# A change to a kernel

A Trainium2 kernel in raw Bass. Each change is traced through the code before it is run; then its result is given, and at the end why.

## The inputs

From the reference program:

~~~python
D_MODEL = 1024
BATCH = 1
SEQ = 512
DEPTH = 2
HEAD_DIM = 64
FOX_HEADS = 6
DIFF_HEADS = 4
DIFF_QK_DIM = 32
DIFF_V_DIM = 64
DSA_HEADS = 6
DSA_KV_DIM = 64
IDX_HEADS = 4
IDX_DIM = 64
DSA_TOPK = 256
ROPE_THETA = 500000.0
ROPE_FRACTION = 4
Q_BLOCK = 128
NORM_EPS = 1e-6
FFN_HIDDEN = -(-8 * D_MODEL // (3 * 256)) * 256
MIX_WIDTH = FOX_HEADS * HEAD_DIM + DIFF_HEADS * DIFF_V_DIM + DSA_HEADS * HEAD_DIM
SPLIT_SIZES = (
    FOX_HEADS * HEAD_DIM,
    FOX_HEADS * HEAD_DIM,
    FOX_HEADS * HEAD_DIM,
    FOX_HEADS,
    DIFF_HEADS * 2 * DIFF_QK_DIM,
    DIFF_HEADS * 2 * DIFF_QK_DIM,
    DIFF_HEADS * DIFF_V_DIM,
    DSA_HEADS * HEAD_DIM,
    DSA_KV_DIM,
    DSA_KV_DIM,
    IDX_HEADS * IDX_DIM,
    IDX_DIM,
    IDX_HEADS,
)
IN_WIDTH = sum(SPLIT_SIZES)
GRID_W = 64
CTX_LEN = 256
ROPE_THETA_2 = 10000.0
A_HEADS = 8
A_KV_HEADS = 2
A_WINDOW = 128
A_BLOCK = 128
B_HEADS = 8
B_Q_LORA = 384
B_KV_LORA = 256
B_NOPE = 64
B_ROPE = 32
B_V = 64
B_BLOCK = 128
def setup_inputs(seed=0):
    out = dict(first_inputs(seed))
    for name, value in second_inputs(seed + 1).items():
        if name != "x":
            out[name + "_2"] = value
    return out
def setup_inputs(seed=0):
    import zlib
    import numpy as np
    out = dict(_drawn_inputs(seed))
    spreads = {}
    factors = {'attn_norm': 4.018,
     'fox_qn': 8.0,
     'fox_kn': 8.0,
     'diff_qn': 8.0,
     'diff_kn': 8.0,
     'diff_lk1': 4.837,
     'diff_lq2': 2.741,
     'diff_subln': 8.0,
     'dsa_qn': 8.0,
     'dsa_kn': 8.0,
     'ffn_norm': 4.813,
     'ctx_2': 3.185,
     'ada_b_2': 8.0,
     'norm_g_2': 8.0,
     'a_sink_2': 8.0,
     'b_q_norm_g_2': 8.0,
     'b_w_uq_2': 5.306,
     'b_kv_norm_g_2': 8.0,
     'c_rpb_2': 8.0}
    for name, (base, spread) in spreads.items():
        noise = np.random.default_rng([zlib.crc32(name.encode()), seed]).standard_normal(out[name].shape)
        drawn = base * np.exp(spread * noise) if base else spread * noise
        out[name] = __import__('jax').numpy.asarray(drawn.astype(out[name].dtype))
    for name, factor in factors.items():
        out[name] = (out[name] * factor).astype(out[name].dtype)
    return out
~~~

## The kernel

This version passes the check below. Parts that the changes do not touch are left out, as marked.

~~~python
from contextlib import ExitStack
import numpy as np
import concourse.bass as bass
from concourse import mybir
F32 = mybir.dt.float32
F32R = mybir.dt.float32r
ALU = mybir.AluOpType
ACT = mybir.ActivationFunctionType
AX = mybir.AxisListType
ds = bass.ds
P = 128
DM = 1024
KD = DM // P
S = 512
CTX = 256
# ... lines 16 to 18 left out
NEG = -1e30
TAKEN = -3e38
NT = S // P
NC = CTX // P
NA = NT + NC
# ... lines 24 to 39 left out
BH, BN, BR = 8, 64, 32
# ... lines 41 to 58 left out
CONST_W = _n
def shape_tables():
# ... lines 61 to 70 left out
    before, after, free = np.where(j >= i, 0, NEG), np.where(j <= i, 0, NEG), np.zeros((P, P))
# ... lines 72 to 100 left out
    def at(self, counts, i):
        b = Base(self)
        for k, v in counts.items():
            b[k] = self[k] + i * v
        return b
# ... lines 106 to 108 left out
    def then_inc(self, *a):
        return self
class Chain:
    def __init__(self, sem):
        self.sem, self.n = sem, 1
    def step(self, ins):
        self.n = self.n + 1
        return ins.then_inc(self.sem, 1)
# ... lines 117 to 129 left out
def build_program(nc, I, consts, out):
    ctx = ExitStack()
    with ctx:
        BASE, END = 16512, 229344
        off = [BASE]
        def at(name, shape, dt, offset):
            size = int(np.prod(shape[1:])) * 4
            assert offset + size <= END, (name, offset + size)
            return nc.alloc_sbuf_tensor_at(name, shape, dt, offset=offset)
# ... lines 139 to 161 left out
        R = X0 + KD * S * 4
        xc_t = at("xc_t", [P, KD, CTX], F32, R)
        R2 = R + KD * CTX * 4
# ... lines 165 to 167 left out
        PJ_END = R + 32768 + 44192
# ... lines 169 to 172 left out
        ada_w = at("ada_w", [P, KD, 640], F32, PJ_END)
# ... lines 174 to 188 left out
        h2_hi = at("h2_hi", [P, KD, ALL], F32R, R2)
        h2_lo = at("h2_lo", [P, KD, ALL], F32R, R2 + 24576)
        B1 = R2 + 49152
        qkv_a = at("qkv_a", [P, NA, 800], F32, B1)
        k_rope = qkv_a[:, :, 768:800]
        latent = at("latent", [P, 5, ALL], F32, B1 + 19200)
        z_out = at("z_out", [P, 2, ALL], F32, B1 + 34560)
        lat_hi = at("lat_hi", [P, 5, ALL], F32R, R2)
# ... lines 197 to 203 stand in the diff
        z_in = at("z_in", [P, 2, ALL], F32, R2 + 24576)
        o_gated = at("o_gated", [P, 2, ALL], F32, R2 + 24576 + 6144)
        q_c = at("q_c", [P, NT, DM], F32, B1)
        k_c = at("k_c", [P, NA, DM], F32, B1 + 16384)
        v_c = at("v_c", [P, NA, DM], F32, B1 + 40960)
        zc_out = at("zc_out", [P, 2, S], F32, B1 + 65536)
        bias_c = at("bias_c", [P, 2, 16, 64], F32, R2 + 16384)
        oc_hi = at("oc_hi", [P, KD, S], F32R, B1)
        oc_lo = at("oc_lo", [P, KD, S], F32R, B1 + 16384)
        o_tok3 = at("o_tok3", [P, NT, DM], F32, R2)
        vecs = at("vecs", [125, P], F32, R + 19000 - 19000 % 32)
        pad_rows = at("pad_rows", [CH, 16, 128], F32, R + 20000)
        class Scratch:
            def __init__(self, tag, staged_at, rest, blocks=12, width=96):
                self.staged = [at(f"staged{tag}{i}", [P, blocks, width], F32, staged_at[i]) for i in range(2)]
                self.qk_parts = [at(f"qk_parts{tag}{i}", [P, 12 * P], F32R, rest + 6144 * i) for i in range(2)]
                self.k_low = [at(f"k_low{tag}{i}", [64, 6 * P], F32R, W0 + 40960 + 3072 * i) for i in range(2)]
                self.qk_t = [at(f"qk_t{tag}{i}", [P, 12 * P], F32, rest + 6144 * i) for i in range(2)]
                self.probs = [at(f"probs{tag}{i}", [P, 6 * P], F32, rest + 12288 + 3072 * i) for i in range(2)]
                self.probs_t = [at(f"probs_t{tag}{i}", [P, 6 * P], F32, rest + 18432 + 3072 * i) for i in range(2)]
# ... lines 224 to 226 left out
        scratch2 = Scratch("2", [SPARE, B1 + 62208], R2 + 24576, 12, 96)
        scratch2w = Scratch("2w", [SPARE, B1 + 62208], R2 + 24576, 12, 128)
        scratch3 = Scratch("3", [SPARE, B1 + 65536], R2 + 24576, 10, 128)
        ps = ctx.enter_context(nc.psum_tensor("ps", [P, 8, 512], F32))
        class NormScratch:
            def __init__(self, tag, base):
                self.sq = at(f"nsq{tag}", [P, 2, ALL], F32, base)
                self.root = at(f"nroot{tag}", [P, ALL], F32, base + 6144)
                self.inv = at(f"ninv{tag}", [P, ALL], F32, base + 9216)
                self.full = at(f"nfull{tag}", [P, 2, ALL], F32, base + 12288)
        ns1 = NormScratch("1", R + 32768)
        ns2 = NormScratch("2", B1)
        ns3 = NormScratch("3", B1 + 40704)
        z_dram = nc.dram_tensor("z_scratch", [P, KD, ALL], F32).ap()
        pad_dram = nc.dram_tensor("bias_scratch", [CH, 16, 128], F32).ap()
        sems = {}
        def semaphore(name):
            sems[name] = ctx.enter_context(nc.semaphore(name))
            return sems[name]
        class Signals:
            pass
        sig = Signals()
        sig.consts = semaphore("consts")
        sig.pad_done = semaphore("pad_done")
        sig.pad_store = semaphore("pad_store")
        sig.out_stored = semaphore("out_stored")
        sig.w_high_done = semaphore("w_high_done")
        sig.w_low_done = semaphore("w_low_done")
        sig.w_used = semaphore("w_used")
        sig.bank_done = semaphore("bank_done")
        sig.evac_act = semaphore("evac_act")
        sig.evac_vec = semaphore("evac_vec")
        sig.sq_ready = semaphore("sq_ready")
        sig.sum_step = semaphore("sum_step")
        sig.root_ready = semaphore("root_ready")
        sig.inv_ready = semaphore("inv_ready")
        sig.full_ready = semaphore("full_ready")
        sig.part_high = semaphore("part_high")
        sig.part_low = semaphore("part_low")
        sig.ctx_part = semaphore("ctx_part")
        sig.staged_ready = semaphore("staged_ready")
        sig.qk_bank = semaphore("qk_bank")
        sig.qk_ready = semaphore("qk_ready")
        sig.qk_low = semaphore("qk_low")
        sig.scores_ready = semaphore("scores_ready")
        sig.max_ready = semaphore("max_ready")
        sig.probs_ready = semaphore("probs_ready")
        sig.probs_turned = semaphore("probs_turned")
        sig.turned_ready = semaphore("turned_ready")
        sig.sum_inverse = semaphore("sum_inverse")
        sig.o_ready = semaphore("o_ready")
        sig.o_done = semaphore("o_done")
        sig.prep_act = semaphore("prep_act")
        sig.prep_vec = semaphore("prep_vec")
        sig.prep_pe = semaphore("prep_pe")
        sig.turn_bank = semaphore("turn_bank")
        sig.turn_full = semaphore("turn_full")
        sig.turn_high = semaphore("turn_high")
        sig.turn_low = semaphore("turn_low")
        sig.z_store0 = semaphore("z_store0")
        sig.z_store1 = semaphore("z_store1")
        sig.z_load0 = semaphore("z_load0")
        sig.z_load1 = semaphore("z_load1")
        sig.silu_ready = semaphore("silu_ready")
        sig.prod_ready = semaphore("prod_ready")
        sig.bias_load0 = semaphore("bias_load0")
        sig.bias_load1 = semaphore("bias_load1")
        sig.bias_masked = semaphore("bias_masked")
        sig.pool_prep = semaphore("pool_prep")
# ... lines 296 to 301 stand in the diff
        sig.cond_ready = semaphore("cond_ready")
        sig.x_turned = semaphore("x_turned")
        sig.x_copied = semaphore("x_copied")
        sig.idx_turned = semaphore("idx_turned")
        sig.idx_copied = semaphore("idx_copied")
        sig.idx_scores = semaphore("idx_scores")
        sig.idx_relu = semaphore("idx_relu")
        sig.idx_used = semaphore("idx_used")
        sig.combined = semaphore("combined")
        names = list(sems)
        landed = [ctx.enter_context(nc.semaphore(f"w_landed{i}")) for i in range(2)]
        vec_chain, act_chain, pool_chain, pe_chain, sp_chain = (
            ctx.enter_context(nc.semaphore(n)) for n in ("vec_steps", "act_steps", "pool_steps", "pe_steps", "sp_steps"))
# ... lines 315 to 336 left out
        def three(e, dst, wh, wl, hh, hl, stationary, start, stop):
            for a, (w, h) in enumerate(((wh, hh), (wh, hl), (wl, hh))):
                lhs, rhs = (w, h) if stationary == "w" else (h, w)
                mm = e.matmul(dst, lhs, rhs, start=start and a == 0, stop=stop and a == 2)
            return mm
# ... lines 342 to 347 stand in the diff
        class Product(Stage):
            def __init__(self, mode, src, groups, kts, width, hi, lo, evac, tokens=S, loop=0, k_at=0, tiles=None,
                         next_size=2048, paced=False):
                self.paced = paced
                self.mode, self.src, self.groups, self.kts, self.width = mode, src, groups, kts, width
                self.hi, self.lo, self.tokens, self.loop, self.evac, self.k_at = hi, lo, tokens, loop, evac, k_at
                self.tiles = (tiles or tokens // P) if mode == "tok" else width // P
                self.spill = mode == "feat" and tokens > S
                self.banks = list(range(self.tiles)) + ([4 + m for m in range(self.tiles)] if self.spill else [])
                self.all_banks = len(self.banks)
                self.pieces = len(kts)
                self.next_size, self.first_size = next_size, kts[0] * width
                self.per = {"piece": self.pieces, "pair": 0, "w_high_done": self.pieces, "w_low_done": self.pieces,
                            "w_used": self.pieces, "bank_done": self.all_banks - 1}
                self.per.update(evac.counts(self))
                self.counts = {k: v * groups for k, v in self.per.items()}
                if self.pieces % 2 == 0:
                    self.per["pair"] = self.pieces // 2
                self.counts["pair"] = self.pieces * groups // 2
                assert self.pieces * groups % 2 == 0 and (self.pieces % 2 == 0 or loop == 0)
# ... lines 368 to 374 left out
            def chunk(self, e, start, k, m):
                if self.paced and m == 0:
                    e.wait_ge(sig.part_low, start["part_low"] - KD + k + 1)
# ... lines 378 to 380 left out
            def between(self, e, B, i, cut, ch):
# ... lines 382 to 422 left out
            def tensor(self, e, B, L, ch):
                start = B
                def body(e, B, i, odd):
                    k0 = self.k_at
                    for j, nk in enumerate(self.kts):
# ... lines 428 to 431 left out
                        for n, (b, m, t0, nt) in enumerate(self.order()):
                            if first and not (isinstance(i, int) and i == 0):
                                name, k = self.evac.taken(self, b)
                                e.wait_ge(sems[name], B[name] + k - self.per[name])
# ... lines 436 to 452 left out
                self.each(e, B, ch, body)
        class InProduct(Product):
            TILES = 24
# ... lines 456 to 462 stand in the diff
                return self.share if not isinstance(i, int) else min(self.share, self.TILES - i * self.share)
            def sync(self, e, B, L, ch):
                def body(e, B, i, odd):
                    at_k = 0
                    for j, nk in enumerate(self.kts):
                        load_piece(e, B, j + odd, self.src(L, i, at_k, nk), nk, self.width)
# ... lines 469 to 481 stand in the diff
                        acc, w, c = ada_acc[:, v, 0:n], ada_w[:, k, 0:n], cond[:, k, v:v + 1]
                        if k == 0:
                            ins = e.tensor_scalar(acc, w, c, None, ALU.mult)
                        else:
# ... lines 486 to 495 stand in the diff
                for m in range(self.mod_tiles(i)):
                    for v in range(2):
                        mm = e.matmul(ps[:, 5, 2 * m + v:2 * m + v + 1], ada_acc[:, v, m * P:(m + 1) * P], ones[:, 0:1],
                                      start=True, stop=True)
                mm.then_inc(sig.ada_done, 1)
            def more_vector(self, e, B, L, i):
                n = self.mod_tiles(i)
                e.wait_ge(sig.ada_done, B["ada_done"] + 1)
                alone(e)
                at = L * self.TILES + i * self.share
                e.tensor_tensor(mod[:].rearrange("p l k v -> p (l k) v")[:, ds(at, n), :],
                                ps[:, 5, 0:2 * n].rearrange("p (k v) -> p k v", v=2),
                                cols[:, ds(at + VEC_AT["ada_b_2"], n)].unsqueeze(2).to_broadcast([P, n, 2]), ALU.add).then_inc(sig.ada_taken, 1)
# ... lines 509 to 518 left out
        class CopyOut(Evac):
            def __init__(self, dst, scale=1.0):
                self.dst, self.scale = dst, scale
# ... lines 522 to 526 left out
            def share(self, e, B, L, st, i, mine):
                for n, (b, m, t0, nt) in enumerate(st.order()):
# ... lines 529 to 535 left out
                    elif self.scale != 1.0:
# ... lines 537 to 543 left out
        class AddOut(Evac):
            def __init__(self, gate=None):
                self.gate = gate
# ... lines 547 to 561 left out
        class SiluOut(Evac):
            def __init__(self, k0, buf):
                self.k0, self.buf = k0, buf
# ... lines 565 to 568 left out
            def scalar(self, e, B, L, st, i, ch):
                n = 0
                for m in range(st.tiles):
                    par = m % 2
                    e.wait_ge(sems[f"z_store{par}"], B[f"z_store{par}"] + 16 * (m // 2))
# ... lines 574 to 580 left out
                    e.dma_start(z_dram[:, self.k0 + i * 4 + m, 0:st.tokens], self.buf[:, par, 0:st.tokens]).then_inc(sems[f"z_store{par}"], 16)
        class KeysIn(Product):
            def __init__(self, *args, **kw):
                super().__init__(*args, **kw)
                self.counts["side_landed"] = 16 * self.pieces
            def sync(self, e, B, L, ch):
                w = I["ab_in_w_2"][0]
                for j in range(2):
                    e.wait_ge(sig.w_low_done, B["piece"] + j + 1)
                    dst = w_raw[j][:, 0:4 * 288].rearrange("p (k c) -> p k c", k=4)
                    e.dma_start(dst[:, :, 256:288], by_k(w, 4 * j, 4, slice(KR, KR + 32))).then_inc(sig.side_landed, 16)
                    e.wait_ge(sig.side_landed, B["side_landed"] + 16 * (j + 1))
                    e.dma_start(dst[:, :, 0:256], by_k(w, 4 * j, 4, slice(KA, KA + 256))).then_inc(landed[j], 16)
        class GateUp(Product):
            def __init__(self, hi, lo, evac, loop):
                super().__init__("feat", None, FFG, [4, 4], 512, hi, lo, evac, loop=loop, paced=True)
                self.per["bank_done"] = 2
                self.counts["bank_done"] = 2 * FFG
# ... lines 599 to 605 left out
            def tensor(self, e, B, L, ch):
                start = B
                def body(e, B, i, odd):
                    for j in range(2):
                        need_piece(e, B, j)
                        wh, wl = (w[j][:, :].rearrange("p (k c) -> p k c", k=KD) for w in (w_high, w_low))
                        for m in range(2):
                            b = 2 * j + m
                            if not (isinstance(i, int) and i == 0):
                                name, k = self.evac.taken(self, b)
                                e.wait_ge(sems[name], B[name] + k - self.per[name])
# ... lines 617 to 624 left out
        class GatedOut(Evac):
# ... lines 626 to 634 left out
            def scalar(self, e, B, L, st, i, ch):
                for m in range(2):
                    self.need(e, B, st, m)
                    e.wait_ge(sig.part_low, B["part_low"])
# ... lines 639 to 642 left out
            def vector(self, e, B, L, st, i, ch):
# ... lines 644 to 647 left out
                for m in range(2):
                    e.wait_ge(sig.part_high, B["part_high"] + m + 1)
                    e.tensor_tensor(act_lo[:, ds(i * 2 + m, 1), :], gated[:, m:m + 1, :],
                                        act_hi[:, ds(i * 2 + m, 1), :].bitcast(F32), ALU.subtract).then_inc(sig.part_low, 1)
        class WideProduct(Product):
            def __init__(self, src, kts, hi, lo, evac, loop_pairs=0, next_size=2048):
                self.mode, self.src, self.kts, self.hi, self.lo, self.evac = "feat", src, kts, hi, lo, evac
                self.tiles, self.spill, self.tokens, self.width, self.all_banks = KD, False, S, DM, KD
                self.paced = False
                self.pieces, self.loop_pairs, self.next_size, self.groups = len(kts), loop_pairs, next_size, 1
                self.counts = {"piece": self.pieces, "pair": self.pieces // 2, "w_high_done": self.pieces,
                               "w_low_done": self.pieces, "w_used": self.pieces, "bank_done": KD - 1}
                self.counts.update(evac.counts(self))
                self.per = self.counts
                self.first_size = kts[0] * DM
                assert self.pieces % 2 == 0
# ... lines 664 to 722 left out
        class Norm(Stage):
            def __init__(self, ns, chunks, spans, hi, lo, mean_over, k_at=0):
                self.ns, self.chunks, self.spans, self.hi, self.lo, self.n, self.k_at = ns, chunks, spans, hi, lo, mean_over, k_at
                c, s = len(chunks), len(spans)
                self.counts = {"sq_ready": c, "sum_step": c, "root_ready": 1, "inv_ready": 1, "full_ready": c,
                               "part_high": c, "part_low": c}
            def scalar(self, e, B, L, ch):
                ns = self.ns
                for n, k in enumerate(self.chunks):
                    if n >= 2:
                        e.wait_ge(sig.sum_step, B["sum_step"] + n - 1)
                    for si, (src, nt, t0, gain, shift) in enumerate(self.spans):
                        ins = e.activation(ns.sq[:, n % 2, t0:t0 + nt], src[:, k, :] if src.shape[1] > 1 else src[:, 0, :], ACT.Square)
                    ins.then_inc(sig.sq_ready, 1)
                e.wait_ge(sig.sum_step, B["sum_step"] + len(self.chunks))
                for si, (src, nt, t0, gain, shift) in enumerate(self.spans):
                    ins = e.activation(ns.root[:, t0:t0 + nt], ps[:, si, 0:nt], ACT.Sqrt, scale=1.0 / self.n, bias=eps_col[:, 0:1])
                ins.then_inc(sig.root_ready, 1)
                T = sum(s[1] for s in self.spans)
                for n, k in enumerate(self.chunks):
                    e.wait_ge(sig.full_ready, B["full_ready"] + n + 1)
# ... lines 744 to 751 left out
            def vector(self, e, B, L, ch):
# ... lines 753 to 755 left out
                e.reciprocal(ns.inv[:, 0:T], ns.root[:, 0:T]).then_inc(sig.inv_ready, 1)
                e.wait_ge(sig.inv_ready, B["inv_ready"] + 1)
                def full(n):
                    k = self.chunks[n]
                    if n >= 2:
                        e.wait_ge(sig.part_low, B["part_low"] + n - 1)
                    for src, nt, t0, gain, shift in self.spans:
                        ins = e.scalar_tensor_tensor(out=ns.full[:, n % 2, t0:t0 + nt], in0=src[:, k, :], scalar=gain(L, k),
# ... lines 764 to 766 left out
                    if self.spans[0][4]:
                        ch.wait(e)
                        for src, nt, t0, gain, shift in self.spans:
                            ins = e.tensor_scalar(ns.full[:, n % 2, t0:t0 + nt], ns.full[:, n % 2, t0:t0 + nt],
                                                  shift(L, k), None, ALU.add)
                    ins.then_inc(sig.full_ready, 1)
                full(0)
                for n in range(len(self.chunks)):
# ... lines 775 to 777 left out
                    e.tensor_tensor(self.lo[:, self.k_at + n, 0:T], ns.full[:, n % 2, 0:T],
                                        self.hi[:, self.k_at + n, 0:T].bitcast(F32), ALU.subtract).then_inc(sig.part_low, 1)
        def backwards(a):
            return a.rearrange("p (r c) -> p r c", c=64)[:, :, ::-1]
        class Attention(Stage):
            def __init__(self, sc, width, nq, nk, tiles, runs, stage, value, store, scale, sink_of=None, bias=False, side=None, copies=1, ahead=1):
                self.sc, self.width, self.nq, self.nk, self.tiles, self.runs = sc, width, nq, nk, tiles, runs
                self.stage, self.value, self.store, self.scale, self.sink_of, self.bias = stage, value, store, scale, sink_of, bias
                self.ahead, self.depth = ahead, 4 if ahead == 2 else 2
                self.side, self.copies, self.rows = side, copies, copies * width
                self.turned = "qk_ready" if copies == 1 else "qk_low"
                self.blocks = nq + nk
                self.chunks = [(a, min(a + 4, self.blocks)) for a in range(0, self.blocks, 4)]
                self.turns = [[(a, min(a + 4, len(t[1]))) for a in range(0, len(t[1]), 4)] for t in tiles]
                self.nturn = sum(len(t) for t in self.turns)
                T = len(tiles)
                self.per = {"staged_ready": 2, "qk_bank": 2 * len(self.chunks), "qk_ready": 2 * len(self.chunks),
                            "scores_ready": 2 * T, "max_ready": 2 * T, "probs_ready": 2 * T,
                            "probs_turned": 2 * self.nturn, "turned_ready": 2 * self.nturn, "o_ready": 2 * T, "o_done": 2 * T,
                            "sum_inverse": 2 * T}
                if copies > 1:
                    self.per["qk_low"] = self.per["qk_ready"]
                if bias:
                    self.per.update({"bias_load0": 32, "bias_load1": 32, "bias_masked": 2})
                self.npairs = sum(n for _, n, _ in runs)
                self.counts = {k: v * self.npairs for k, v in self.per.items()}
# ... lines 804 to 826 left out
            def gpsimd(self, e, B, L, ch):
                nch, T = len(self.chunks), len(self.tiles)
                def body(e, B, h, extra, last):
                    for par in range(2):
                        e.wait_ge(sig.qk_bank, B["qk_bank"] + (par - 1) * nch)
                        alone(e)
                        ins = self.stage(e, self.sc.staged[par], h + par, extra, par)
# ... lines 834 to 964 left out
            def vector(self, e, B, L, ch):
                sc, T, w, nch = self.sc, len(self.tiles), self.width, len(self.chunks)
                def cut_qk(e, B, par, c):
                    a, b = self.chunks[c]
                    parts = sc.qk_parts[par % 2]
# ... lines 970 to 982 left out
                    for x, (low, full, high) in enumerate(cuts):
# ... lines 984 to 986 left out
                        ins = e.tensor_tensor(low, full, high.bitcast(F32), ALU.subtract)
# ... lines 988 to 1052 left out
        class TurnOut(Stage):
            def __init__(self, o_tok, nt, hi, lo, gate, reverse=False):
                self.reverse = reverse
                self.o_tok, self.nt, self.hi, self.lo, self.gate = o_tok, nt, hi, lo, gate
                self.T = nt * P
                self.counts = {"turn_bank": KD, "turn_full": KD if gate else 0, "turn_high": KD, "turn_low": KD}
                if gate:
                    self.counts.update({"z_load0": 16 * KD // 2, "z_load1": 16 * KD // 2})
# ... lines 1061 to 1087 left out
            def vector(self, e, B, L, ch):
                def full(k):
                    e.wait_ge(sig.turn_bank, B["turn_bank"] + k + 1)
                    e.wait_ge(sems[f"z_load{k % 2}"], B[f"z_load{k % 2}"] + 16 * (k // 2 + 1))
# ... lines 1092 to 1097 left out
                    e.tensor_tensor(o, s, z, ALU.mult).then_inc(sig.turn_full, 1)
# ... lines 1099 to 1113 left out
        class Start(Stage):
            counts = {"consts": 16 * LOADS, "x_turned": 9, "x_copied": 9, "cond_ready": 2, "pool_prep": 2, "pad_store": 16,
                      "pad_done": 16, "w_high_done": 1, "w_low_done": 1, "evac_vec": 8, "evac_act": 8, "silu_ready": 2, "prod_ready": 2, "prep_vec": 1}
            def sync(self, e, B, L, ch):
                e.dma_start(con[:], consts).then_inc(sig.consts, 16)
                e.dma_start(x_rows[:, 0:NT, :], I["x"][0].rearrange("(t p) d -> p t d", p=P)).then_inc(sig.consts, 16)
                for name, w in VEC_ROWS:
                    src = I[name]
                    flat = src.rearrange("a b -> (a b)") if len(src.shape) == 2 else src
                    e.dma_start(vecs[VEC_AT[name]:VEC_AT[name] + w, :], flat.rearrange("(k p) -> k p", p=P)).then_inc(sig.consts, 16)
                for name, w in ROWS:
                    lo, hi = ROW_AT[name]
                    src = bass.AP(I[name].tensor, 0, [[0, P], [w, DEPTH], [1, w]])
                    e.dma_start(rows[:, :, lo:hi], src).then_inc(sig.consts, 16)
                e.dma_start(sink[:], bass.AP(I["a_sink_2"].tensor, 0, [[0, P], [1, 8]])).then_inc(sig.consts, 16)
                e.wait_ge(sig.pool_prep, B["pool_prep"] + 2)
                e.dma_start(pad_rows[:, 0:15, 48:79], I["c_rpb_2"][0]).then_inc(sig.pad_done, 16)
                e.wait_ge(sig.pad_done, B["pad_done"] + 16)
                e.dma_start(pad_dram, pad_rows[:]).then_inc(sig.pad_store, 16)
# ... lines 1133 to 1135 left out
            def tensor(self, e, B, L, ch):
                e.wait_ge(sig.consts, B["consts"] + 16 * LOADS)
# ... lines 1138 to 1145 left out
            def vector(self, e, B, L, ch):
                e.sem_inc(sig.evac_vec, 8)
                e.sem_inc(sig.prod_ready, 2)
                e.memset(eps_col[:], EPS).then_inc(sig.prep_vec, 1)
                e.wait_ge(sig.consts, B["consts"] + 16 * LOADS)
# ... lines 1151 to 1181 left out
        SQ_AT = {FQ: 0, DQ: 768, SQ_: 1280}
        def sl(a, n, w=24):
            return small[:, a:a + w]
        class Heads(Stage):
            counts = {"prep_act": 6, "prep_vec": 6, "prep_pe": 1}
            def scalar(self, e, B, L, ch):
                for t in range(NT):
                    for c, h, w, _ in NORMS:
                        ins = e.activation(squares[:, t, SQ_AT[c]:SQ_AT[c] + h * w], proj[:, t, c:c + h * w], ACT.Square)
                        if c != SQ_:
                            ch.step(ins)
                    ins.then_inc(sig.prep_act, 1)
                e.wait_ge(sig.prep_vec, B["prep_vec"] + 1)
# ... lines 1195 to 1198 left out
                e.wait_ge(sig.prep_vec, B["prep_vec"] + 2)
                ss, rt = (small[:, a:a + 140].rearrange("p (t g) -> p t g", t=NT) for a in (0, 140))
                for c, h, w, g in NORMS:
                    ins = e.activation(rt[:, :, g:g + h], ss[:, :, g:g + h], ACT.Sqrt, scale=1.0 / w, bias=eps_col[:, 0:1])
                    if c != SQ_:
                        ch.step(ins)
                ins.then_inc(sig.prep_act, 1)
            def vector(self, e, B, L, ch):
# ... lines 1207 to 1218 left out
                e.scalar_tensor_tensor(out=az, in0=zf, scalar=-1.0, in1=zf, op0=ALU.mult, op1=ALU.max).then_inc(sig.prep_vec, 1)
                e.wait_ge(sig.prep_act, B["prep_act"] + NT)
                ss, inv = (small[:, a:a + 140].rearrange("p (t g) -> p t g", t=NT) for a in (0, 280))
                for c, h, w, g in NORMS:
                    s4 = squares[:, :, SQ_AT[c]:SQ_AT[c] + h * w].rearrange("p t (h w) -> p t h w", h=h)
                    ins = e.reduce_sum(ss[:, :, g:g + h], s4, AX.X)
                    if c != SQ_:
                        ch.step(ins)
                ins.then_inc(sig.prep_vec, 1)
                e.wait_ge(sig.prep_act, B["prep_act"] + NT + 1)
                ch.wait(e)
                e.tensor_tensor(lf, mn, lg, ALU.subtract).then_inc(sig.prep_vec, 1)
# ... lines 1231 to 1248 left out
                for c, h, w in ((DQ, 16, 32), (SQ_, 7, 64), (IQ, 5, 64)):
                    half = w // 8
                    x = proj[:, :, c:c + h * w].rearrange("p t (h w) -> p t h w", h=h)
                    cs, sn = (bc(cst(f"{f}{w}").rearrange("p (t d) -> p t d", t=NT).unsqueeze(2), [P, NT, h, half]) for f in ("cos", "sin"))
                    tmps = [rope_tmp[:, n, 0:NT * h * half].rearrange("p (t h d) -> p t h d", t=NT, h=h) for n in range(4)]
# ... lines 1254 to 1256 left out
                e.tensor_copy(gate_cols[:, 0, :, :, 0], cum).then_inc(sig.prep_vec, 1)
                ch.step(e.tensor_scalar(gate_cols[:, 1, :, :, 1], cum, -1.0, None, ALU.mult))
                e.memset(gate_cols[:, 0, :, :, 1], 1.0).then_inc(sig.prep_vec, 1)
                e.memset(gate_cols[:, 1, :, :, 0], 1.0).then_inc(sig.prep_vec, 1)
            def tensor(self, e, B, L, ch):
                e.wait_ge(sig.prep_vec, B["prep_vec"] + 3)
# ... lines 1263 to 1331 left out
        class Combine(Stage):
            counts = {"prep_act": 1, "prep_vec": 1, "combined": 1}
            def vector(self, e, B, L, ch):
# ... lines 1335 to 1342 left out
                e.reduce_sum(small[:, 0:16].rearrange("p (t v) -> p t v", t=NT),
                                 rope_tmp[:, :, 0:256].rearrange("p t (v d) -> p t v d", v=4), AX.X).then_inc(sig.prep_vec, 1)
# ... lines 1345 to 1351 left out
                e.tensor_tensor(d4, d4, bc(rows_l[:, lo:hi].unsqueeze(1).unsqueeze(1), [P, NT, 4, 64]), ALU.mult).then_inc(sig.combined, 1)
            def scalar(self, e, B, L, ch):
                e.wait_ge(sig.prep_vec, B["prep_vec"] + 1)
                e.activation(small[:, 16:32], small[:, 0:16], ACT.Sqrt, scale=1.0 / 64, bias=eps_col[:, 0:1]).then_inc(sig.prep_act, 1)
        class ContextIn(Stage):
            counts = {"ctx_part": 16, "x_turned": KD, "x_copied": KD}
            def scalar(self, e, B, L, ch):
                e.dma_start(x_rows[:, 0:NC, :], I["ctx_2"][0].rearrange("(t p) d -> p t d", p=P)).then_inc(sig.ctx_part, 16)
# ... lines 1360 to 1369 left out
        class ModGain(Stage):
            counts = {"mod_ready": 1}
            def vector(self, e, B, L, ch):
                a = VEC_AT["norm_g_2"]
                m = mod[:, :, KD:2 * KD, :]
                g = cols[:, a:a + 16].rearrange("p (l k) -> p l k", l=DEPTH).unsqueeze(3)
# ... lines 1376 to 1392 stand in the diff
                super().__init__(ns, list(range(KD)), [(x_t, S, 0, lambda L, k: cols[:, g + k:g + k + 1], None)], None, None, DM)
                self.counts = {"sq_ready": KD, "sum_step": KD, "root_ready": 1, "inv_ready": 1, "full_ready": KD,
                               "x_turned": NT, "x_copied": NT, "out_stored": 16 * NT}
# ... lines 1396 to 1402 left out
            def vector(self, e, B, L, ch):
                ns = self.ns
                e.wait_ge(sig.root_ready, B["root_ready"] + 1)
                e.reciprocal(ns.inv[:, 0:S], ns.root[:, 0:S]).then_inc(sig.inv_ready, 1)
                e.wait_ge(sig.inv_ready, B["inv_ready"] + 1)
                for k in range(KD):
                    e.scalar_tensor_tensor(out=x_t[:, k, :], in0=x_t[:, k, :], scalar=self.spans[0][3](0, k),
                                               in1=ns.inv[:, 0:S], op0=ALU.mult, op1=ALU.mult).then_inc(sig.full_ready, 1)
# ... lines 1411 to 1413 left out
            def tensor(self, e, B, L, ch):
                Norm.tensor(self, e, B, L, ch)
                e.wait_ge(sig.full_ready, B["full_ready"] + KD)
# ... lines 1417 to 1420 left out
            def sync(self, e, B, L, ch):
                for t in range(NT):
                    e.wait_ge(sig.x_copied, B["x_copied"] + t + 1)
                    e.dma_start(out[0, t * P:(t + 1) * P, :], x_rows[:, t, :]).then_inc(sig.out_stored, 16)
                e.wait_ge(sig.out_stored, B["out_stored"] + 16 * NT)
        def by_k(w, k0, nk, cols_, l=None):
            w = w if l is None else w[ds(l, 1)].rearrange("a k c -> (a k) c")
            return w[k0 * P:(k0 + nk) * P, cols_].rearrange("(k p) c -> p k c", p=P)
        def down_rows(L, k, nk):
            w = I["w_down"][ds(L, 1), ds(k * P, nk * P), :]
# ... lines 1431 to 1487 left out
        def from_in(mode, c0, width, evac, w="ab_in_w_2", **kw):
            return Product(mode, lambda L, g, k0, nk: by_k(I[w][0], k0, nk, ds(g * width + c0, width)), kw.pop("groups", 1), [4, 4],
# ... lines 1490 to 1506 left out
        def bias_source(h, half):
            return pad_windows[ds(h, 1), :, 1 - half:15 - half, :].rearrange("h u r c -> (h u) r c")
        window = Attention(scratch2w, 64, NA, NA, window_tiles, [(0, 2, 0), (4, 2, 1)],
                           lambda e, st, h, kv, par: [e.tensor_copy(*side_by_side(st, 0, 6, 2, qkv_a[:, :, ds(h * 64, 64)])),
                                                      e.tensor_copy(*side_by_side(st, 6, 12, 2, qkv_a[:, :, 512 + 64 * kv:576 + 64 * kv]))],
                           lambda h, par, kt, kv: qkv_a[:, kt, 640 + 64 * kv:704 + 64 * kv],
                           lambda h, par, t, kv: o_tok2[:, t, ds(h * 64 + par * 64, 64)], HD ** -0.5,
                           sink_of=lambda h: ds(h, 1), copies=2)
        mla = Attention(scratch2, 96, NA, NA, latent_tiles, [(0, BH // 2, 0)],
                        lambda e, st, h, x, par: [e.tensor_copy(st[:, 0:6, 0:96], q_b[:, :, ds(h * 96, 96)]),
                                                  e.tensor_copy(st[:, 6:12, 0:64], kv_b[:, :, ds(h * 128, 64)]),
                                                  e.tensor_copy(st[:, 6:12, 64:96], k_rope[:])],
# ... lines 1519 to 1527 left out
        block_two = [
            ContextIn(), ModGain(),
# ... lines 1530 to 1535 stand in the diff
            from_in("feat", ZB, 512, SiluOut(4, z_out), tokens=ALL),
            Norm(ns3, [0, 1, 2], latent_spans(), lat_hi, lat_lo, QL),
# ... lines 1538 to 1546 stand in the diff
            Norm(ns2, list(range(KD)), mod_spans(1), h2_hi, h2_lo, DM),
            from_in("tok", 0, 512, CopyOut(lambda i, m, t0: q_c[:, m, ds(i * 512, 512)], HD ** -0.5), w="c_in_w_2", groups=2, paced=True),
            from_in("tok", DM, 512, CopyOut(lambda i, m, t0: k_c[:, m, ds(i * 512, 512)]), w="c_in_w_2", groups=2, tokens=ALL),
# ... lines 1550 to 1553 left out
            WideProduct(lambda L, k, nk: by_k(I["c_out_w_2"][0], k, nk, slice(0, DM)), [2] * 4, oc_hi, oc_lo, AddOut(1)),
# ... lines 1555 to 1567 left out
        def enter(e, B, before, but=()):
            for n in sorted({n for s in before for n, v in s.counts.items() if v and n not in STREAM + but}):
                e.wait_ge(sems[n], B[n])
        def run(e, engine, ch, barrier=True):
            for n in SIGNALS[engine]:
                e.sem_inc(sems[n], HEAD_START if n in PIPELINED else 1)
# ... lines 1574 to 1576 left out
            def play(e, B, L, stages, before):
                for s in stages:
                    f, used = METHODS[engine](s)
                    if used:
                        if barrier and before:
                            paced = engine == "tensor" and s.paced
                            enter(e, B, before, ("part_high", "part_low", "full_ready") if paced else ())
                            ch.wait(e)
# ... lines 1585 to 1591 stand in the diff
            B.add(layer_counts, DEPTH)
            play(e, B, 0, block_two, [layer_one[-1]])
        def method(name, pick):
# ... lines 1595 to 1598 left out
        METHODS = {"sync": method("sync", lambda s: s.sync), "scalar": method("scalar", lambda s: s.scalar),
                   "vector": method("vector", lambda s: s.vector), "tensor": method("tensor", lambda s: s.tensor),
                   "gpsimd": method("gpsimd", lambda s: s.gpsimd)}
        PIPELINED = ("qk_bank", "scores_ready", "max_ready", "probs_ready", "probs_turned", "turned_ready", "o_ready", "o_done")
        HEAD_START = 16
        SIGNALS = {
# ... lines 1605 to 1611 stand in the diff
            "gpsimd": ["staged_ready", "bias_masked", "pool_prep"],
        }
        assert sorted(sum(SIGNALS.values(), [])) == sorted(n for n in names if not n.startswith(("w_", "bias_load")))
# ... lines 1615 to 1632 left out
INPUTS = ["x", "attn_norm", "w_in", "fox_fb", "fox_qn", "fox_kn", "diff_qn", "diff_kn", "diff_lq1", "diff_lk1", "diff_lq2",
          "diff_lk2", "diff_subln", "dsa_qn", "dsa_kn", "w_out", "ffn_norm", "w_gate_up", "w_down", "c_2", "ctx_2",
          "c_ctx_2", "ada_w_2", "ada_b_2", "norm_g_2", "ab_in_w_2", "ab_out_w_2", "a_sink_2", "b_q_norm_g_2",
          "b_w_uq_2", "b_kv_norm_g_2", "b_w_ukv_2", "c_in_w_2", "c_out_w_2", "c_rpb_2", "final_g_2"]
def kernel(**inputs):
# ... lines 1638 to 1646 left out
    consts = nc.dram_tensor("tables", (P, CONST_W), F32, kind="ExternalInput").ap()
    out = nc.dram_tensor("out", (1, S, DM), F32, kind="ExternalOutput").ap()
    build_program(nc, aps, consts, out)
    r = run_bass_kernel_spmd(nc, [arrays], core_ids=[0])
    return r.results[0]["out"]
~~~

## The check

Each version is built for the chip and then run in the instruction-level simulator with its race detector on. The run must end, and the outputs must be finite and agree with the reference within bounds. A version can fail by a data race, a semaphore race, a deadlock, NaN or inf, wrong values, a read of memory that it has not written, or a refusal by the build. The simulator fills memory that was never written with NaN and refuses most reads of bytes that still belong to an earlier tile.

## Change 1, to the kernel above

~~~diff
--- before.py
+++ after.py
@@ -197,7 +197,8 @@
         lat_lo = at("lat_lo", [P, 5, ALL], F32R, R2 + 15360)
         q_b = at("q_b", [P, NA, 768], F32, B1 + 19200)
         kv_b = at("kv_b", [P, NA, 1024], F32, B1 + 19200 + 18432)
-        rope2 = at("rope2", [P, 4, NT, 320], F32, R2 + 24576)
+        rope_a = at("rope_a", [P, 4, NT, 320], F32, B1 + 40704)
+        rope_b = at("rope_b", [P, 4, NT, 128], F32, R2 + 32768)
         o_tok2 = at("o_tok2", [P, NA, DM], F32, R2)
         o2_hi = at("o2_hi", [P, KD, ALL], F32R, B1)
         o2_lo = at("o2_lo", [P, KD, ALL], F32R, B1 + 24576)
@@ -296,6 +297,7 @@
         sig.mod_ready = semaphore("mod_ready")
         sig.side_landed = semaphore("side_landed")
         sig.ada_landed = semaphore("ada_landed")
+        sig.ada_half = semaphore("ada_half")
         sig.ada_added = semaphore("ada_added")
         sig.ada_done = semaphore("ada_done")
         sig.ada_taken = semaphore("ada_taken")
@@ -342,6 +344,7 @@
         class Stage:
             counts = {}
             paced = False
+            aside = False
             def sync(self, e, B, L, ch):
                 pass
             scalar = vector = gpsimd = tensor = sync
@@ -456,7 +459,7 @@
             def __init__(self, *args, **kw):
                 super().__init__(*args, **kw)
                 self.share = -(-self.TILES // self.groups)
-                more = {"ada_landed": 16, "ada_added": 2, "ada_done": 1, "ada_taken": 1}
+                more = {"ada_landed": 32, "ada_half": 1, "ada_added": 2, "ada_done": 1, "ada_taken": 1}
                 self.per.update(more)
                 self.counts.update({k: v * self.groups for k, v in more.items()})
             def mod_tiles(self, i):
@@ -469,13 +472,15 @@
                         at_k += nk
                     n = self.mod_tiles(i)
                     e.wait_ge(sig.sq_ready, B["sq_ready"])
-                    e.wait_ge(sig.ada_added, B["ada_added"])
-                    e.dma_start(ada_w[:, :, 0:n * P], by_k(I["ada_w_2"], 0, KD, ds(i * (self.share * P), n * P), L)).then_inc(sig.ada_landed, 16)
+                    for half, free in enumerate(("ada_half", "ada_added")):
+                        e.wait_ge(sems[free], B[free])
+                        src = by_k(I["ada_w_2"], 4 * half, 4, ds(i * (self.share * P), n * P), L)
+                        e.dma_start(ada_w[:, 4 * half:4 * half + 4, 0:n * P], src).then_inc(sig.ada_landed, 16)
                 self.each(e, B, ch, body)
             def between(self, e, B, i, cut, ch):
                 n = self.mod_tiles(i) * P
+                e.wait_ge(sig.ada_landed, B["ada_landed"] + 16 * (cut + 1))
                 if cut == 0:
-                    e.wait_ge(sig.ada_landed, B["ada_landed"] + 16)
                     e.wait_ge(sig.ada_done, B["ada_done"])
                 for k in range(4 * cut, 4 * cut + 4):
                     for v in range(2):
@@ -486,10 +491,14 @@
                             ins = e.scalar_tensor_tensor(out=acc, in0=w, scalar=c, in1=acc, op0=ALU.mult, op1=ALU.add)
                         if k == KD - 1:
                             ins.then_inc(sig.ada_added, 1)
+                        elif k == 3 and v == 1:
+                            ins.then_inc(sig.ada_half, 1)
                         else:
                             ch.step(ins)
                     if k < KD - 1:
                         ch.wait(e)
+                    if k == 3:
+                        e.wait_ge(sig.ada_half, B["ada_half"] + 1)
             def more_tensor(self, e, B, L, i):
                 e.wait_ge(sig.ada_added, B["ada_added"] + 2)
                 e.wait_ge(sig.ada_taken, B["ada_taken"])
@@ -1376,17 +1385,17 @@
                 e.scalar_tensor_tensor(out=m, in0=m, scalar=1.0, in1=bc(g, [P, DEPTH, KD, 2]), op0=ALU.add, op1=ALU.mult).then_inc(sig.mod_ready, 1)
         class Rotary2(Stage):
             counts = {"combined": 1}
+            aside = True
+            def __init__(self, parts, tmp):
+                self.parts, self.tmp = parts, tmp
             def vector(self, e, B, L, ch):
-                for n, (x, h, pr, f) in enumerate(((qkv_a[:, 0:NT, 0:640].rearrange("p t (h d m) -> p t h d m", h=10, m=2), 10, 32, "a"),
-                                                   (q_b[:, 0:NT, :].rearrange("p t (h w) -> p t h w", h=BH)[:, :, :, 64:96].rearrange("p t h (d m) -> p t h d m", m=2), BH, 16, "b"),
-                                                   (k_rope[:, 0:NT, :].rearrange("p t (h d m) -> p t h d m", h=1, m=2), 1, 16, "b"))):
+                for n, (x, h, pr, f) in enumerate(self.parts):
                     cs, sn = (bc(cst(g + f).rearrange("p (t d) -> p t d", t=NT).unsqueeze(2), [P, NT, h, pr]) for g in ("cos", "sin"))
-                    tmps = [rope2[:, i, :, 0:h * pr].rearrange("p t (h d) -> p t h d", h=h) for i in range(4)]
+                    tmps = [self.tmp[:, i, :, 0:h * pr].rearrange("p t (h d) -> p t h d", h=h) for i in range(4)]
                     ins = rotate(e, ch, x[:, :, :, :, 0], x[:, :, :, :, 1], cs, sn, tmps)
-                    if n < 2:
+                    if n < len(self.parts) - 1:
                         ch.step(ins)
-                    else:
-                        ins.then_inc(sig.combined, 1)
+                ins.then_inc(sig.combined, 1)
         class Finish(Norm):
             def __init__(self, ns):
                 g = VEC_AT["final_g_2"]
@@ -1530,6 +1539,8 @@
             Norm(ns2, list(range(KD)), mod_spans(0), h2_hi, h2_lo, DM),
             from_in("tok", QA, 512, CopyOut(lambda i, m, t0: qkv_a[:, m, 0:512]), tokens=ALL, paced=True),
             KeysIn("tok", None, 1, [4, 4], 288, h2_hi, h2_lo, CopyOut(lambda i, m, t0: qkv_a[:, m, 512:800]), tokens=ALL),
+            Rotary2([(qkv_a[:, 0:NT, 0:640].rearrange("p t (h d m) -> p t h d m", h=10, m=2), 10, 32, "a"),
+                     (k_rope[:, 0:NT, :].rearrange("p t (h d m) -> p t h d m", h=1, m=2), 1, 16, "b")], rope_a),
             from_in("feat", CQ, 512, CopyOut(lat_dst), tokens=ALL),
             from_in("feat", CQ + 512, 128, CopyOut(lambda i, m, t0: lat_dst(1, m, t0)), tokens=ALL),
             from_in("feat", ZA, 512, SiluOut(0, z_out), tokens=ALL),
@@ -1538,9 +1549,11 @@
             Norm(ns3, [3, 4], latent_spans(), lat_hi, lat_lo, KVL, k_at=3),
             Product("tok", lambda L, g, k0, nk: by_k(I["b_w_uq_2"][0], k0, nk, ds(g * 384, 384)), 2, [3], 384, lat_hi, lat_lo,
                     CopyOut(lambda i, m, t0: q_b[:, m, i * 384:(i + 1) * 384]), tokens=ALL),
+            Rotary2([(q_b[:, 0:NT, :].rearrange("p t (h w) -> p t h w", h=BH)[:, :, :, 64:96].rearrange("p t h (d m) -> p t h d m", m=2),
+                      BH, 16, "b")], rope_b),
             Product("tok", lambda L, g, k0, nk: by_k(I["b_w_ukv_2"][0], k0, nk, ds(g * 512, 512)), 2, [2], 512, lat_hi, lat_lo,
                     CopyOut(lambda i, m, t0: kv_b[:, m, i * 512:(i + 1) * 512]), tokens=ALL, k_at=3),
-            Rotary2(), window, mla,
+            window, mla,
             TurnOut(o_tok2, NA, o2_hi, o2_lo, True),
             Product("feat", lambda L, g, k0, nk: by_k(I["ab_out_w_2"][0], k0, nk, ds(g * 512, 512)), 2, [4, 4], 512, o2_hi, o2_lo,
                     AddOut(0), tokens=ALL),
@@ -1585,7 +1598,8 @@
                             alone(e)
                         f(e, B, L, ch)
                     B.add(s.counts)
-                    before = [s]
+                    if not s.aside:
+                        before = [s]
             play(e, B, 0, [start], [])
             B0 = Base(B)
             ch.loop(e, DEPTH, lambda e, L: play(e, B0.at(layer_counts, L), L, layer_one, [start, layer_one[-1]]))
@@ -1605,7 +1619,7 @@
             "sync": ["side_landed", "ada_landed", "consts", "pad_done", "pad_store", "out_stored"],
             "scalar": ["o_done", "sq_ready", "root_ready", "part_high", "qk_ready", "probs_ready", "prep_act", "turn_high", "z_store0",
                        "z_store1", "z_load0", "z_load1", "silu_ready", "cond_ready", "idx_copied", "idx_relu", "evac_act", "ctx_part"],
-            "vector": ["qk_low", "ada_added", "ada_taken", "inv_ready", "full_ready", "part_low", "max_ready", "turned_ready", "sum_inverse", "prep_vec", "turn_full",
+            "vector": ["ada_half", "qk_low", "ada_added", "ada_taken", "inv_ready", "full_ready", "part_low", "max_ready", "turned_ready", "sum_inverse", "prep_vec", "turn_full",
                        "turn_low", "prod_ready", "x_copied", "mod_ready", "idx_used", "combined", "evac_vec"],
             "tensor": ["ada_done", "bank_done", "sum_step", "qk_bank", "scores_ready", "probs_turned", "o_ready", "prep_pe", "turn_bank",
                        "x_turned", "idx_turned", "idx_scores"],
~~~

### Trace

1. Hunks in order.
- Buffers: `rope2` (R2+24576) becomes `rope_a` at B1+40704, shape [P,4,4,320], and `rope_b` at R2+32768, shape [P,4,4,128].
- New semaphore `ada_half`.
- `Stage.aside = False`.
- `InProduct` counts: `ada_landed` goes from 16 to 32 per group, and `ada_half` is 1.
- `InProduct.sync`: one DMA into `ada_w` becomes two, rows 0:4 and 4:8, both on `ada_landed`.
- `between`: a landed wait per cut, and `ada_half` incremented at k=3, v=1 and then waited for.
- `Rotary2` takes its parts and scratch, and is `aside`.
- `block_two`: one Rotary2 after `KeysIn`, one after the q_b product, none before `window`.
- `play`: `before` is not moved by an aside stage.
- `SIGNALS["vector"]` gains `ada_half`.

2. Space and overlap of `rope_a`. Its size is 4*4*320*4 = 20480 bytes, so it spans B1+40704 to B1+61184. At that time `qkv_a` is B1 to B1+19200, `latent` B1+19200 to 34560, and `z_out` B1+34560 to 40704. The scratch begins exactly where `z_out` ends. Later users of the bytes are `ns3` (B1+40704 to 59136) and `kv_b` (B1+37632 to 62208). The end is below `staged` at B1+62208, which fits under END already.

3. Can ScalarE write `ns3.sq` while the first Rotary2 still uses `rope_a`? The Norm on ns3 enters by waiting for the counts of the stage before it, ZB, and that stage is reached through CQ and CQ+512, whose entries wait on one another. The vector engine issues its part of those evacuations after the rotation in its own strict FIFO. Norm's own `full` also publishes two span writes by an increment on the last one, so a later increment standing for earlier work on that engine is how the printed code signals. The `Evac` split lines are left out, but `evac_vec` is a vector signal. No fault is seen.

4. `rope_b` is 4*4*128*4 = 8192 bytes, from R2+32768 to R2+40960. `lat_hi` and `lat_lo` end at R2+30720, so the ukv product running beside it may read them freely. `h2_lo` (R2+24576 to 49152) was last read by the ZB product, and two Norms and a product have been entered since. Attention scratch `qk_parts` from R2+24576 begins only after `window` enters on the ukv product's counts, whose vector evacuations follow the rotation. This place holds.

5. Rotated data before first read. The first Rotary2 enters on `KeysIn`, so columns 512:800 have been evacuated, and `KeysIn` itself entered on QA, so 0:512 have too. Its second part is `k_rope`, columns 768:800. The second Rotary2 enters on the uq product, which fills all of `q_b`. Widths: 10*32 = 320 fits rope_a, 8*16 = 128 fits rope_b. `window` and `mla` read later, past the ukv evacuation. With `before` unmoved, CQ still waits for `KeysIn`; `B.add(s.counts)` runs on every engine, so `combined` stays consistent although nothing waits on it here.

6. `ada_half` bookkeeping. Its name is in the vector list, so the sorted assertion matches and it starts at 1. Group i has one increment, at k=3, v=1, and sync waits `B["ada_half"]`, which demands that all earlier groups have read rows 0:4. Group 0 passes at the head start; a middle group needs group i-1's first half. Rows 4:8 wait for `ada_added`, two per group. The overwrites of `ada_w` are ordered. The chain loses one step at k=3, v=1, and `e.wait_ge(sig.ada_half, B["ada_half"] + 1)` replaces it before k=4 reads `acc`.

7. The landed count. Sync issues, for half 0, `e.dma_start(ada_w[:, 0:4, ...]).then_inc(sig.ada_landed, 16)`, then waits `ada_added` >= B, then issues half 1 with the same semaphore. Nothing makes sync wait for half 0 to land. Vector at cut 0 waits `e.wait_ge(sig.ada_landed, B["ada_landed"] + 16 * (cut + 1))`, that is B+16, and at cut 1, B+32. Question: can B+16 be reached by anything but half 0?

8. Group 0: `ada_half` and `ada_added` are both at their head start when sync arrives, so both DMAs are issued back to back and are in flight together. The Trainium skill's DMA page says that the engines a DMA uses finish independently and each post a separate +1, that one issuing engine gives no FIFO completion, and that with two DMAs in flight on one semaphore the lower wait can pass before the earlier one has landed. So B+16 can be eight from half 0 and eight from half 1. Vector would then read `ada_w[:, 0:4]` rows not yet written.

9. A middle group i: half 0 of group i may issue after group i-1's k=3, and half 1 after its k=7. No landed wait stands on sync between them, so overlap is possible there as well. The last group is alike. The earlier group's 32 have been consumed by vector's cut 1 wait before `ada_added`, but half 0 of group i may start before that? Its gate `ada_half` of group i-1 comes before vector's B+32 wait for group i-1. So half 0 of group i can be in flight with half 1 of group i-1.

10. Other multi-DMA semaphores in the printed code differ: `consts` is waited for at its total, `side_landed` is waited for on the issuing queue between uses, and `z_store` has one semaphore per parity with a wait before each reuse. None closes the `ada_landed` case.

11. Legality and deadlock: the DMAs are plain SBUF loads with 128 partitions outermost. Waits go sync to vector and back, with half 0 of a group never needing a later vector step, so no cycle is seen.

12. Weighing: the rotary moves hold. The `ada_landed` wait for a partial count, with two unordered DMAs incrementing it, is the fault met first, in the first layer's first group, on the semaphore itself before any value. The forecast is a semaphore race, with a data race on `ada_w` as its consequence.

Verdict before the run: it fails with a semaphore race (chance of passing: 17 in 100).

### Result

The version failed with a semaphore race.

~~~text
SemaphoreRace: DVE (I-17271) waits for semaphore $149 ada_landed >= 17, which can be met by SP (I-282) (incremented it to 17) and also by SP (I-294) (incremented it to 33): on hardware the wait may pass after either.
~~~

## Trying a fix

Steps 7 and 8 found it. DVE I-17271 is the cut 0 wait, 1 + 16 = 17. SP I-282 is half 0 and reaches 17; SP I-294 is half 1 and reaches 33. Each half needs its own semaphore, which also closes the overlap between groups in step 9.

~~~diff
--- before.py
+++ after.py
@@ -298,4 +298,5 @@
         sig.side_landed = semaphore("side_landed")
         sig.ada_landed = semaphore("ada_landed")
+        sig.ada_landed2 = semaphore("ada_landed2")
         sig.ada_half = semaphore("ada_half")
         sig.ada_added = semaphore("ada_added")
@@ -460,5 +461,5 @@
                 super().__init__(*args, **kw)
                 self.share = -(-self.TILES // self.groups)
-                more = {"ada_landed": 32, "ada_half": 1, "ada_added": 2, "ada_done": 1, "ada_taken": 1}
+                more = {"ada_landed": 16, "ada_landed2": 16, "ada_half": 1, "ada_added": 2, "ada_done": 1, "ada_taken": 1}
                 self.per.update(more)
                 self.counts.update({k: v * self.groups for k, v in more.items()})
@@ -476,9 +477,11 @@
                         e.wait_ge(sems[free], B[free])
                         src = by_k(I["ada_w_2"], 4 * half, 4, ds(i * (self.share * P), n * P), L)
-                        e.dma_start(ada_w[:, 4 * half:4 * half + 4, 0:n * P], src).then_inc(sig.ada_landed, 16)
+                        arrived = ("ada_landed", "ada_landed2")[half]
+                        e.dma_start(ada_w[:, 4 * half:4 * half + 4, 0:n * P], src).then_inc(sems[arrived], 16)
                 self.each(e, B, ch, body)
             def between(self, e, B, i, cut, ch):
                 n = self.mod_tiles(i) * P
-                e.wait_ge(sig.ada_landed, B["ada_landed"] + 16 * (cut + 1))
+                arrived = ("ada_landed", "ada_landed2")[cut]
+                e.wait_ge(sems[arrived], B[arrived] + 16)
                 if cut == 0:
                     e.wait_ge(sig.ada_done, B["ada_done"])
@@ -1617,5 +1620,5 @@
         HEAD_START = 16
         SIGNALS = {
-            "sync": ["side_landed", "ada_landed", "consts", "pad_done", "pad_store", "out_stored"],
+            "sync": ["side_landed", "ada_landed", "ada_landed2", "consts", "pad_done", "pad_store", "out_stored"],
             "scalar": ["o_done", "sq_ready", "root_ready", "part_high", "qk_ready", "probs_ready", "prep_act", "turn_high", "z_store0",
                        "z_store1", "z_load0", "z_load1", "silu_ready", "cond_ready", "idx_copied", "idx_relu", "evac_act", "ctx_part"],
~~~

Each half is now counted alone. The next load of rows 0:4 waits for `ada_half`, and that of rows 4:8 for `ada_added`; both come after the vector wait on the same half, so no later increment can stand in. The new name is counted, listed and given its head start. The remaining risk is one more semaphore and a race of the moved rotations that this fault hid, which steps 3 to 5 make unlikely. Chance of passing: 87 in 100.

The patched version passed the check.

The run confirms that one semaphore per half cures the fault, and that no race of the moved rotations was hidden in the simulator; the patched version was not run on a chip. The try says that this "closes the overlap between groups in step 9". The two loads may still overlap, and only the mixed count is gone. No order is added and the split stays, at the price of one more semaphore.

## Why change 1 failed

The checker's rule, as its message gives it, is that a wait which different increments can meet is refused. An increment that the wait did not count but that could stand in for a counted one is safe only when it is ordered after the wait or after the increments that the wait counted, and half 1 was ordered after neither.

Before the change there was one DMA per group, and the next was sent only after `ada_added`, which vector raises after its landed wait.

A chip would be exposed too. The Trainium skill's DMA page has completion arrive as separate +1 writes, and reports stale data on trn2 when two DMAs in flight shared a semaphore. This kernel on a chip: not run.

The trace in hindsight. The forecast was right. Step 8 decided it: in group 0 both gates hold their head start, so nothing holds back the second DMA. The patched version does not have this case. Step 2's list of later users of the bytes of `rope_a` is not complete: `o2_lo`, `k_c` and `v_c` overlap them too, but they are written only after `window` and `mla`, so the verdict does not change. Step 3 leaned on the left-out `Evac` lines; the pass of the patched version, which keeps the rotary moves, settles that doubt and those of steps 4 and 5 for the simulator only.

To carry over. When one DMA is split into two that count on one semaphore, check whether the second can be issued before the first has landed and also before the consumer's wait for the first has passed; if it is ordered after neither, a wait for the partial count does not show which half has landed.
